# A change to a kernel

A Trainium2 kernel in Tile for eight cores. Each change is traced through the code before it is run; then its result is given, and at the end why.

## The inputs

From the reference program:

~~~python
D_MODEL = 2048
BATCH = 1
SEQ = 256
DEPTH = 2
N_HEADS = 16
HEAD_DIM = 128
N_KV_HEADS = 4
Q_GROUP = N_HEADS // N_KV_HEADS
ATT_WIDTH = N_HEADS * HEAD_DIM
KV_WIDTH = N_KV_HEADS * HEAD_DIM
MOBA_BLOCK = 256
MOBA_TOPK = 3
Q_CHUNK = 128
SWA_WINDOW = 128
SWA_BLOCK = 128
NUM_BUCKETS = 32
MAX_DISTANCE = 128
D_FF = 5504
CONV_WIDTH = 3
N_A_LAYERS = DEPTH // 2
N_B_LAYERS = DEPTH - N_A_LAYERS
ALPHA = (2.0 * DEPTH) ** 0.25
BETA = (8.0 * DEPTH) ** -0.25
LN_EPS = 1e-5
NEG = -1e30
kernel_name = "yoco_moba_swa_convffn_deepnorm"
_drawn_inputs = setup_float32
def setup_float32(seed: int = 0) -> dict:
    key = jax.random.key(0)
    ks = jax.random.split(key, 16)
    f32 = jnp.float32
    nrm = lambda k, shape, s: jax.random.normal(k, shape, f32) * s
    x = nrm(ks[0], (BATCH, SEQ, D_MODEL), 1.0)
    rel_bias = nrm(ks[1], (NUM_BUCKETS, N_HEADS), 0.5)
    qkv_scale = jnp.concatenate([jnp.ones((2 * ATT_WIDTH,), f32), jnp.full((ATT_WIDTH,), BETA, f32)])
    moba_w_qkv = nrm(ks[2], (N_A_LAYERS, D_MODEL, 3 * ATT_WIDTH), D_MODEL ** -0.5) * qkv_scale
    moba_w_o = nrm(ks[3], (N_A_LAYERS, ATT_WIDTH, D_MODEL), BETA * ATT_WIDTH ** -0.5)
    kv_scale = jnp.concatenate([jnp.ones((KV_WIDTH,), f32), jnp.full((KV_WIDTH,), BETA, f32)])
    swa_w_kv = nrm(ks[4], (D_MODEL, 2 * KV_WIDTH), D_MODEL ** -0.5) * kv_scale
    swa_w_q = nrm(ks[5], (N_B_LAYERS, D_MODEL, ATT_WIDTH), D_MODEL ** -0.5)
    swa_sinks = nrm(ks[6], (N_B_LAYERS, N_HEADS), 1.0)
    swa_w_o = nrm(ks[7], (N_B_LAYERS, ATT_WIDTH, D_MODEL), BETA * ATT_WIDTH ** -0.5)
    ffn_w_up = nrm(ks[8], (DEPTH, D_MODEL, 2 * D_FF), D_MODEL ** -0.5)
    ffn_conv_w = nrm(ks[9], (DEPTH, CONV_WIDTH, 2 * D_FF), CONV_WIDTH ** -0.5)
    ffn_conv_b = nrm(ks[10], (DEPTH, 2 * D_FF), 0.01)
    ffn_w_down = nrm(ks[11], (DEPTH, D_FF, D_MODEL), BETA * D_FF ** -0.5)
    ln_g = 1.0 + nrm(ks[12], (DEPTH, 2, D_MODEL), 0.02)
    ln_b = nrm(ks[13], (DEPTH, 2, D_MODEL), 0.02)
    return {"x": x, "rel_bias": rel_bias, "moba_w_qkv": moba_w_qkv, "moba_w_o": moba_w_o,
            "swa_w_kv": swa_w_kv, "swa_w_q": swa_w_q, "swa_sinks": swa_sinks, "swa_w_o": swa_w_o,
            "ffn_w_up": ffn_w_up, "ffn_conv_w": ffn_conv_w, "ffn_conv_b": ffn_conv_b,
            "ffn_w_down": ffn_w_down, "ln_g": ln_g, "ln_b": ln_b}
def setup_float32(seed=0):
    import zlib
    import numpy as np
    out = dict(_drawn_inputs(seed))
    spreads = {}
    factors = {'swa_sinks': 25.728, 'ffn_conv_b': 8.0, 'rel_bias': 2.822, 'swa_w_q': 2.747}
    for name, (base, spread) in spreads.items():
        noise = np.random.default_rng([zlib.crc32(name.encode()), seed]).standard_normal(out[name].shape)
        drawn = base * np.exp(spread * noise) if base else spread * noise
        out[name] = __import__('jax').numpy.asarray(drawn.astype(out[name].dtype))
    for name, factor in factors.items():
        out[name] = (out[name] * factor).astype(out[name].dtype)
    return out
def setup_inputs():
    return {k: jnp.asarray(v).astype(jnp.bfloat16) for k, v in setup_float32(0).items()}
~~~

## The kernel

This version passes the check below. Lines that stand in the diff are not repeated here, as marked.

~~~python
import math
import ml_dtypes
import numpy as np
import concourse.bass as bass
from concourse import mybir
BF = mybir.dt.bfloat16
F32 = mybir.dt.float32
ACT = mybir.ActivationFunctionType
ALU = mybir.AluOpType
AX = mybir.AxisListType
GROUPS = [list(range(8))]
ALL8 = ("core_a", "core_b", "hbm")
D = 2048
KT = 16
HD = 128
DFF = 5504
CH = 688
ALPHA = 4.0 ** 0.25
EPS = 1e-5
NEG = -1e30
SCALE = HD ** -0.5
NV = 384
def input_shard_spec():
    return {
        "rel_bias": (None, ALL8),
        "moba_w_o": (None, ALL8, None),
        "swa_w_q": (None, None, ALL8),
        "swa_sinks": (None, ALL8),
        "swa_w_o": (None, ALL8, None),
        "ffn_w_down": (None, ALL8, None),
    }
def _bucket(n):
    n = max(n, 0)
    if n < 16:
        return n
    big = 16 + int(np.float32(np.log(np.float32(n) / np.float32(16))) / np.float32(math.log(8.0)) * np.float32(16))
    return min(big, 31)
def _onehot():
    oh = np.zeros((33, 2, NV), np.float32)
    for i in range(NV):
        d = 255 - i
        oh[_bucket(d), :, i] = 1.0
        if d < 0:
            oh[32, :, i] = NEG
        if d >= 128:
            oh[32, 1, i] = NEG
    return oh.astype(ml_dtypes.bfloat16)
def kernel(tc, ins, outs):
    nc = tc.nc
    out = outs[0]
    V, S, T, G = nc.vector, nc.scalar, nc.tensor, nc.gpsimd
    ident_d = nc.inline_tensor(np.eye(128, dtype=np.float32).astype(ml_dtypes.bfloat16), name="ident_d")
    bind = np.zeros((128, 128), np.float32)
    for p in range(128):
        bind[p, p % 16::16] = 1.0 / D
    bind_d = nc.inline_tensor(bind, name="bind_d")
    oh_d = nc.inline_tensor(_onehot(), name="oh_d")
    skew_d = nc.dram_tensor("skew_d", [128, 4 * NV], BF, kind="Internal")
    with (
        tc.sbuf_pool(name="wt", bufs=1) as wt,
        tc.sbuf_pool(name="cst", bufs=1) as cst,
        tc.sbuf_pool(name="act", bufs=2) as sb,
        tc.psum_pool(name="ps", bufs=1) as ps,
    ):
        def up_ps(shape, name, dt=F32):
            return ps.tile(shape, dt, tag="up", bufs=3, name=name)
        def dn_ps(shape, name, dt=F32):
            return ps.tile(shape, dt, tag="dn", bufs=2, name=name)
        def at_ps(shape, name, dt=F32):
# ... lines 70 to 75 stand in the diff
                tc.add_manual_dep(
                    ins_.ins, chain[-4].ins.name,
                    mybir.DependencyInfo(mybir.DependencyClass.Sync, mybir.DependencyReason.DATA),
# ... lines 79 to 85 stand in the diff
        nc.scalar.dma_start(out=ident[:], in_=ident_d[:])
        oh = scr1[0:33, 3072:3072 + 2 * NV].rearrange("p (a n) -> p a n", a=2)
        nc.scalar.dma_start(out=oh, in_=oh_d[:])
        rb = cst.tile([33, 2], BF, name="rb")
        nc.scalar.dma_start(out=rb[0:32, :], in_=ins["rel_bias"][:, :])
        bindt = cst.tile([128, 128], F32, name="bindt")
        nc.scalar.dma_start(out=bindt[:], in_=bind_d[:])
# ... lines 93 to 115 stand in the diff
        for hf in range(2):
            r_ = cst.tile([128, 256], BF, name=f"xres{hf}")
            wload(r_[:], x[0, bass.ds(pid * 16 + hf * 128, 16), :].rearrange("t (c f) -> c t f", c=8))
            hres.append(r_)
        gb = cst.tile([128, 8, 256], BF, name="gb")
        for i in range(4):
# ... lines 122 to 128 stand in the diff
                out=crow[3 * l:3 * l + 3, :, :],
                in_=ins["ffn_conv_w"][l].rearrange("j (g f) -> j g f", g=2)[:, :, bass.ds(pid * CH, CH)],
            )
        nc.sync.dma_start(
            out=crow[6:8, :, :],
            in_=ins["ffn_conv_b"].rearrange("l (g f) -> l g f", g=2)[:, :, bass.ds(pid * CH, CH)],
        )
        def load_up(l):
            g = wt.tile([128, KT, CH], BF, tag=f"ug{l}", name=f"upg{l}")
            v = wt.tile([128, KT, CH], BF, tag=f"uv{l}", name=f"upv{l}")
            src = ins["ffn_w_up"][l].rearrange("(k p) f -> p k f", p=128)
# ... lines 140 to 147 stand in the diff
            src = ins["ffn_w_down"][l]
            for k in range(4):
# ... lines 150 to 156 stand in the diff
        wup[0] = load_up(0)
        wdn[0] = load_down(0)
# ... lines 159 to 247 stand in the diff
                    T.matmul(vp[:], lhsT=src(l, hf, k), rhs=wv0[:, k, :], start=k == 0, stop=k == KT - 1)
                else:
                    T.matmul(vp[:], lhsT=wkv1[:, 1, k, :], rhs=src(l, hf, k), start=k == 0, stop=k == KT - 1)
            if l == 0:
                S.copy(vts[l][:, hf, :], vp[:])
# ... lines 253 to 265 stand in the diff
            L = sb.tile([128, 2, 257], F32, tag="L", bufs=1, name="L")
            V.scalar_tensor_tensor(L[:, :, 0:nk], sp[:], SCALE, biast[:, 2 * l:2 * l + 2, 256 - nk:256], ALU.mult, ALU.add)
            if ext:
                V.tensor_copy(L[:, :, nk:nk + 1], sink[:].unsqueeze(2))
            nmx = sb.tile([128, 2], F32, tag="nmx", name="nmx")
            V.tensor_reduce(nmx[:], L[:, :, 0:nk + ext], AX.X, ALU.max, negate=True)
            P = sb.tile([128, 2, 257], BF, tag="P", name="P")
            sm = sb.tile([128, 2], F32, tag="sm", name="sm")
            for h in range(2):
                S.activation(P[:, h, 0:nk + ext], L[:, h, 0:nk + ext], ACT.Exp, bias=nmx[:, h:h + 1], accum_out=sm[:, h:h + 1])
            rs = sb.tile([128, 2], F32, tag="rs", name="rs")
            V.reciprocal(rs[:], sm[:])
# ... lines 278 to 289 stand in the diff
                    v_ = vts[l][:, b, h * 128:(h + 1) * 128] if l == 0 else vts[l][:, b, :]
# ... lines 291 to 322 stand in the diff
            V.tensor_copy(mv[:, 0:2], mp[:])
            V.tensor_tensor(mv[:, 2:3], mv[:, 0:1], mv[:, 0:1], ALU.mult)
# ... lines 325 to 406 stand in the diff
                return ga[0:112, 4, :] if k == 4 else ga[:, k, :]
            def rhs(k, n):
                c = slice(n * 512, (n + 1) * 512)
# ... lines 410 to 432 stand in the diff
~~~

## The check

Each version is built for the chip and then run in the instruction-level simulator with its race detector on. The run must end, and the outputs must be finite and agree with the reference within bounds. A version can fail by a data race, a semaphore race, a deadlock, NaN or inf, wrong values, a read of memory that it has not written, or a refusal by the build. The simulator fills memory that was never written with NaN and refuses most reads of bytes that still belong to an earlier tile. Tile gives a tile its slot at its first write; tiles of one tag take their slots in the order in which the code first writes them, while other ready work may be reordered; a deadlock over slots is found when the kernel is built.

## Change 1, to the kernel above

~~~diff
--- before.py
+++ after.py
@@ -70,6 +70,9 @@
             return ps.tile(shape, dt, tag="att", bufs=3, name=name)
         pid = nc.sync.partition_id()
         chain = []
+        late = []
+        cum = [0.0]
+        eta = {}
         def wload(o, i):
             ins_ = nc.sync.dma_start(out=o, in_=i)
             if len(chain) >= 4:
@@ -79,7 +82,11 @@
                     reason="load pacing",
                 )
             chain.append(ins_)
-            return ins_
+            n = 2
+            for d_ in o.shape:
+                n *= d_
+            cum[0] += n / 0.32e6
+            return 3.6 + cum[0]
         scr0 = wt.tile([128, KT, CH], BF, tag="ug1", name="scr0")[:].rearrange("p k f -> p (k f)")
         scr1 = wt.tile([128, KT, CH], BF, tag="uv1", name="scr1")[:].rearrange("p k f -> p (k f)")
         ident = cst.tile([128, 128], BF, name="ident")
@@ -93,23 +100,23 @@
         x = ins["x"]
         xtok = []
         xa = scr0[:, 0:D]
-        wload(xa[:, 0:1024], x[0, 0:128, 0:1024])
-        wload(xa[:, 1024:2048], x[0, 0:128, 1024:2048])
+        eta["x0a"] = wload(xa[:, 0:1024], x[0, 0:128, 0:1024])
+        eta["x0b"] = wload(xa[:, 1024:2048], x[0, 0:128, 1024:2048])
         xtok.append(xa)
         wqkv = ins["moba_w_qkv"][0].rearrange("(k p) f -> p k f", p=128)
         wq0 = wt.tile([128, KT, 256], BF, tag="wa", name="wq0")
         wk0 = wt.tile([128, KT, 256], BF, tag="wb", name="wk0")
         wv0 = wt.tile([128, KT, 256], BF, tag="wc", name="wv0")
-        for w_, base in ((wq0, 0), (wk0, 2048), (wv0, 4096)):
+        for nm, w_, base in (("q0", wq0, 0), ("k0", wk0, 2048), ("v0", wv0, 4096)):
             for k0 in (0, 8):
-                wload(w_[:, k0:k0 + 8, :], wqkv[:, k0:k0 + 8, bass.ds(pid * 256 + base, 256)])
+                eta[nm] = wload(w_[:, k0:k0 + 8, :], wqkv[:, k0:k0 + 8, bass.ds(pid * 256 + base, 256)])
         xb = scr0[:, D:2 * D]
-        wload(xb, x[0, 128:256, :])
+        eta["x1"] = wload(xb, x[0, 128:256, :])
         xtok.append(xb)
         def load_wo(src, tag, name):
             w = wt.tile([128, 2, D], BF, tag=tag, name=name)
             for h in range(2):
-                wload(w[:, h, :], src[0, h * 128:(h + 1) * 128, :])
+                eta[name] = wload(w[:, h, :], src[0, h * 128:(h + 1) * 128, :])
             return w
         wo0 = load_wo(ins["moba_w_o"], "wo0", "wo0")
         hres = []
@@ -122,7 +129,12 @@
             for j, nm in enumerate(("ln_g", "ln_b")):
                 src = ins[nm][i // 2, i % 2]
                 ap = bass.AP(src.tensor, src.offset, [[256, 8], [0, 16], [1, 256]])
-                nc.scalar.dma_start(out=gb[:, 2 * i + j, :], in_=ap)
+                if i == 0:
+                    wload(gb[:, 2 * i + j, :], ap)
+                else:
+                    late.append((gb[:, 2 * i + j, :], ap))
+        for o_, i_ in late:
+            nc.scalar.dma_start(out=o_, in_=i_)
         crow = scr1[0:8, 0:2 * CH].rearrange("p (a n) -> p a n", a=2)
         for l in range(2):
             nc.sync.dma_start(
@@ -140,8 +152,8 @@
             for c0, cn, ks in ((0, 256, 8), (256, 432, 4)):
                 for w_, base in ((g, 0), (v, DFF)):
                     for k0 in range(0, KT, ks):
-                        wload(w_[:, k0:k0 + ks, c0:c0 + cn], src[:, k0:k0 + ks, bass.ds(pid * CH + base + c0, cn)])
-            return g, v
+                        eta[f"u{l}_{c0}"] = wload(w_[:, k0:k0 + ks, c0:c0 + cn], src[:, k0:k0 + ks, bass.ds(pid * CH + base + c0, cn)])
+            return g, v, wt.tile([128, KT, 128], BF, tag="wr", name=f"rem{l}")
         def load_down(l):
             a = wt.tile([128, 4, D], BF, tag="ug0" if l else "dn0a", name=f"dna{l}")
             b = wt.tile([128, 2, D], BF, tag="uv0" if l else "wc", name=f"dnb{l}")
@@ -150,7 +162,7 @@
                 wload(a[:, k, :], src[k * 128:(k + 1) * 128, :])
             wload(b[0:112, 0, :], src[512:624, :])
             nc.gpsimd.memset(b[0:64, 1, :], 0.0)
-            wload(b[64:128, 1, :], src[624:688, :])
+            eta[f"d{l}"] = wload(b[64:128, 1, :], src[624:688, :])
             return a, b
         wup = [None, None]
         wdn = [None, None]
@@ -159,89 +171,92 @@
         wq1 = wt.tile([128, KT, 256], BF, tag="wa", name="wq1")
         sq = ins["swa_w_q"][0].rearrange("(k p) f -> p k f", p=128)
         for k0 in (0, 8):
-            wload(wq1[:, k0:k0 + 8, :], sq[:, k0:k0 + 8, :])
+            eta["q1"] = wload(wq1[:, k0:k0 + 8, :], sq[:, k0:k0 + 8, :])
         wkv1 = wt.tile([128, 2, KT, HD], BF, tag="wb", name="wkv1")
         skv = ins["swa_w_kv"].rearrange("(k p) f -> p k f", p=128)
         kvh = pid // 2
         for j in range(2):
-            wload(wkv1[:, j, :, :], skv[:, :, bass.ds(kvh * HD + j * 512, HD)])
+            eta["kv1"] = wload(wkv1[:, j, :, :], skv[:, :, bass.ds(kvh * HD + j * 512, HD)])
         wo1 = load_wo(ins["swa_w_o"], "wo0", "wo1")
         wup[1] = load_up(1)
         wdn[1] = load_down(1)
         sink = cst.tile([128, 2], BF, name="sink")
         nc.scalar.dma_start(out=sink[:], in_=ins["swa_sinks"].broadcast_to([128, 2]))
-        V.memset(rb[32:33, :], 1.0)
         rbx = cst.tile([33, 2, 128], BF, name="rbx")
-        V.tensor_copy(rbx[:], rb[:].unsqueeze(2).broadcast_to([33, 2, 128]))
         vrep = scr1[:, 1536:1536 + 4 * NV].rearrange("p (a n) -> p a n", a=4)
-        for l in range(2):
-            for h in range(2):
-                p_ = at_ps([128, NV], "vps")
-                T.matmul(p_[:], lhsT=rbx[:, h, :], rhs=oh[:, l, :], start=True, stop=True)
-                V.tensor_copy(vrep[:, 2 * l + h, :], p_[:])
-        nc.scalar.dma_start(out=skew_d[:, :], in_=vrep.rearrange("p a b -> p (a b)"))
         biast = cst.tile([128, 4, 256], BF, name="biast")
-        for q in range(4):
-            ap = bass.AP(skew_d[:, :].tensor, 127 + q * NV, [[4 * NV - 1, 128], [1, 256]])
-            nc.scalar.dma_start(out=biast[:, q, :], in_=ap)
         scal = cst.tile([128, 11, 8], F32, name="scal")
-        cps = at_ps([128, 11, 8], "cps", BF)
-        for s in range(10):
-            gi, ti = divmod(s, 5)
-            n = 112 if ti == 4 else 128
-            T.transpose(cps[0:n, s, :], crow[:, gi, ti * 128:ti * 128 + n], ident[0:8, 0:8])
-        for gi in range(2):
-            T.transpose(cps[64 * gi:64 * gi + 64, 10, :], crow[:, gi, 624:688], ident[0:8, 0:8])
-        for s0, s1, n in ((0, 4, 128), (4, 5, 112), (5, 9, 128), (9, 10, 112), (10, 11, 128)):
-            V.tensor_copy(scal[0:n, s0:s1, :], cps[0:n, s0:s1, :])
         mhalf = cst.tile([128, 1], F32, name="mhalf")
-        V.memset(mhalf[:], -0.5)
         recv = [cst.tile([128, 8, 256], BF, name=f"recv{h}") for h in range(2)]
         hT = [cst.tile([128, 8, 256], BF, name=f"hT{h}") for h in range(2)]
-        fin = hT
         qTs = [cst.tile([128, 2, 128], BF, name=f"qT{h}") for h in range(2)]
         kTs = [cst.tile([128, 2, 256], BF, name="kT0"), cst.tile([128, 1, 256], BF, name="kT1")]
         vts = [cst.tile([128, 2, 256], BF, name="vt0"), cst.tile([128, 2, 128], BF, name="vt1")]
         ubuf = [cst.tile([128, 11, 130], BF, name=f"ub{h}") for h in range(2)]
         gact = [cst.tile([128, 6, 128], BF, name=f"ga{h}") for h in range(2)]
-        V.memset(ubuf[0][:, :, 0:2], 0.0)
-        for h in range(2):
-            V.memset(gact[h][:], 0.0)
-        V.memset(ubuf[0][:, 4, :], 0.0)
-        V.memset(ubuf[0][:, 9, :], 0.0)
-        xT = []
-        def make_xT(hf):
-            t = scr0[:, (2 + hf) * D:(3 + hf) * D].rearrange("p (k t) -> p k t", k=KT)
-            for b in range(2):
-                p_ = up_ps([128, 8, 128], "xtp", BF)
-                for j in range(8):
-                    k = b * 8 + j
-                    T.transpose(p_[:, j, :], xtok[hf][:, k * 128:(k + 1) * 128], ident[:])
-                if b == 0:
-                    V.tensor_copy(t[:, 0:8, :], p_[:])
-                else:
-                    S.copy(t[:, 8:16, :], p_[:])
-            xT.append(t)
+        xT = [scr0[:, (2 + h) * D:(3 + h) * D].rearrange("p (k t) -> p k t", k=KT) for h in range(2)]
+        U = 0.064
+        def g_setup():
+            yield 0, 0, 0
+            V.memset(rb[32:33, :], 1.0)
+            V.memset(mhalf[:], -0.5)
+            V.memset(ubuf[0][:, :, 0:2], 0.0)
+            for h in range(2):
+                G.memset(gact[h][:], 0.0)
+            V.tensor_copy(rbx[:], rb[:].unsqueeze(2).broadcast_to([33, 2, 128]))
+            yield 0, 1.2, 4.5
+            for l in range(2):
+                for h in range(2):
+                    p_ = at_ps([128, NV], "vps")
+                    T.matmul(p_[:], lhsT=rbx[:, h, :], rhs=oh[:, l, :], start=True, stop=True)
+                    V.tensor_copy(vrep[:, 2 * l + h, :], p_[:])
+            nc.scalar.dma_start(out=skew_d[:, :], in_=vrep.rearrange("p a b -> p (a b)"))
+            for q in range(4):
+                ap = bass.AP(skew_d[:, :].tensor, 127 + q * NV, [[4 * NV - 1, 128], [1, 256]])
+                nc.scalar.dma_start(out=biast[:, q, :], in_=ap)
+            yield 0, 1.0, eta["wo0"] + 1.5
+            cps = at_ps([128, 11, 8], "cps", BF)
+            for i in range(5):
+                n = 112 if i == 4 else 128
+                for gi in range(2):
+                    T.transpose(cps[0:n, 2 * i + gi, :], crow[:, gi, i * 128:i * 128 + n], ident[0:8, 0:8])
+            for gi in range(2):
+                T.transpose(cps[64 * gi:64 * gi + 64, 10, :], crow[:, gi, 624:688], ident[0:8, 0:8])
+            for s0, s1, n in ((0, 8, 128), (8, 10, 112), (10, 11, 128)):
+                V.tensor_copy(scal[0:n, s0:s1, :], cps[0:n, s0:s1, :])
         def src(l, hf, k):
             if l == 0:
                 return xT[hf][:, k, :]
             return hT[hf][:, :, k * 16:(k + 1) * 16]
         def ksrc(hf, k):
             return hT[hf][:, :, k * 16:(k + 1) * 16]
-        def proj(l, hf):
+        done = set()
+        def g_xT(hf):
+            for b in range(2):
+                yield 0, 8 * U, eta["x0a" if b == 0 else "x0b"] if hf == 0 else eta["x1"]
+                p_ = up_ps([128, 8, 128], "xtp", BF)
+                for j in range(8):
+                    k = b * 8 + j
+                    T.transpose(p_[:, j, :], xtok[hf][:, k * 128:(k + 1) * 128], ident[:])
+                V.tensor_copy(xT[hf][:, b * 8:b * 8 + 4, :], p_[:, 0:4, :])
+                S.copy(xT[hf][:, b * 8 + 4:b * 8 + 8, :], p_[:, 4:8, :])
+        def g_proj(l, hf):
             wq = wq0 if l == 0 else wq1
             nk = 2 if l == 0 else 1
             qp = at_ps([128, 2, 128], "qp")
             for h in range(2):
+                yield 0, 16 * U, eta[f"q{l}"]
                 for k in range(KT):
                     T.matmul(qp[:, h, :], lhsT=wq[:, k, h * 128:(h + 1) * 128], rhs=src(l, hf, k), start=k == 0, stop=k == KT - 1)
             S.copy(qTs[hf][:], qp[:])
             kp = at_ps([128, nk, 128], "kp")
             for h in range(nk):
+                yield 0, 16 * U, eta["k0" if l == 0 else "kv1"]
                 for k in range(KT):
                     w_ = wk0[:, k, h * 128:(h + 1) * 128] if l == 0 else wkv1[:, 0, k, :]
                     T.matmul(kp[:, h, :], lhsT=w_, rhs=src(l, hf, k), start=k == 0, stop=k == KT - 1)
             V.tensor_copy(kTs[l][:, :, hf * 128:(hf + 1) * 128], kp[:])
+            yield 0, 16 * nk * U, eta["v0" if l == 0 else "kv1"]
             vp = at_ps([128, nk * 128], "vp")
             for k in range(KT):
                 if l == 0:
@@ -253,13 +268,15 @@
             else:
                 vT = sb.tile([128, 128], BF, tag="vT", name="vT")
                 S.copy(vT[:], vp[:])
-                vtp = at_ps([128, 128], "vtp", BF)
-                T.transpose(vtp[:], vT[:], ident[:])
-                V.tensor_copy(vts[l][:, hf, :], vtp[:])
-        def attn(l, hf):
+                vT_[hf] = vT
+        vT_ = [None, None]
+        def g_attn(l, hf, res):
             nb = hf + 1
             nk = nb * 128
             ext = l
+            if hf:
+                assert ("v", l, 0) in done
+            yield 0, 0.1 * nb, 0
             sp = at_ps([128, 2, nk], "sp")
             for h in range(2):
                 T.matmul(sp[:, h, :], lhsT=qTs[hf][:, h, :], rhs=kTs[l][:, h if l == 0 else 0, 0:nk], start=True, stop=True)
@@ -278,12 +295,20 @@
             P2 = sb.tile([128, 2, 256], BF, tag="P2", name="P2")
             for h in range(2):
                 V.tensor_scalar(P2[:, h, 0:nk], P[:, h, 0:nk], rs[:, h:h + 1], None, ALU.mult)
+            if l == 1:
+                yield 0.3, 0.06, 0
+                vtp = at_ps([128, 128], "vtp", BF)
+                T.transpose(vtp[:], vT_[hf][:], ident[:])
+                V.tensor_copy(vts[l][:, hf, :], vtp[:])
+            done.add(("v", l, hf))
+            yield 2.3 + 0.4 * nb, 0.1 * nb, 0
             tp = at_ps([128, 2, nb, 128], "tp", BF)
             for h in range(2):
                 for b in range(nb):
                     T.transpose(tp[:, h, b, :], P2[:, h, b * 128:(b + 1) * 128], ident[:])
             PT = sb.tile([128, 2, 2, 128], BF, tag="PT", name="PT")
             V.tensor_copy(PT[:, :, 0:nb, :], tp[:])
+            yield 0.6, 0.1 * nb, 0
             op = at_ps([128, 2, 128], "op")
             for h in range(2):
                 for b in range(nb):
@@ -291,32 +316,40 @@
                     T.matmul(op[:, h, :], lhsT=v_, rhs=PT[:, h, b, :], start=b == 0, stop=b == nb - 1)
             oT = sb.tile([128, 2, 128], BF, tag="oT", name="oT")
             S.copy(oT[:], op[:])
-            return oT
-        def contract(cc, sem, hf, lhs, rhs, nkt):
+            res.append(oT)
+        def g_contract(cc, sem, hf, lhs, rhs, ks, e, w0):
             part = sb.tile([128, D], BF, tag="big", name="part")
             inc = 0
             for n in range(4):
+                yield w0 if n == 0 else 0, 4 * len(ks) * U, e
                 p_ = dn_ps([128, 512], "dnp")
-                for k in range(nkt):
-                    T.matmul(p_[:], lhsT=lhs(k), rhs=rhs(k, n), start=k == 0, stop=k == nkt - 1)
-                if n % 2 == 0:
-                    S.copy(part[:, n * 512:(n + 1) * 512], p_[:])
-                else:
-                    V.tensor_copy(part[:, n * 512:(n + 1) * 512], p_[:])
+                for k in ks:
+                    T.matmul(p_[:], lhsT=lhs(k), rhs=rhs(k, n), start=k == ks[0], stop=k == ks[-1])
+                b0 = n * 512
+                S.copy(part[:, b0:b0 + 256], p_[:, 0:256])
+                V.tensor_copy(part[:, b0 + 256:b0 + 512], p_[:, 256:512])
+                if n % 2:
                     c = n // 2
                     inc += cc.remote_dma_broadcast_einops(
                         recv[hf][64 * c:64 * c + 64], part[:, c * 1024:(c + 1) * 1024], remote_sem=sem,
                         rearrange="R (S t) (c f) -> S (c t) R f", sizes=dict(c=4),
                     )
             cc.wait_inc(sem, inc, acquire=[recv[hf][:]])
-        def norm(cc, sem, hf, ln, last):
+        def g_norm(cc, sem, hf, ln, last):
+            yield 2.9, 0, 0
+            rv = recv[hf]
+            t4 = sb.tile([128, 4, 256], BF, tag="t4", bufs=1, name="t4")
+            V.tensor_tensor(t4[:], rv[:, 0:4, :], rv[:, 4:8, :], ALU.add)
+            t2 = sb.tile([128, 2, 256], BF, tag="t2", bufs=1, name="t2")
+            V.tensor_tensor(t2[:], t4[:, 0:2, :], t4[:, 2:4, :], ALU.add)
             red = sb.tile([128, 256], F32, tag="red", bufs=1, name="red")
-            V.tensor_reduce(red[:], recv[hf][:].rearrange("p r f -> p f r"), AX.X, ALU.add)
-            y = sb.tile([128, 256], F32, tag="y", bufs=1, name="y")
+            V.tensor_tensor(red[:], t2[:, 0, :], t2[:, 1, :], ALU.add)
+            y = sb.tile([128, 256], F32, tag="y", name="y")
             st = sb.tile([128, 2], F32, tag="st", name="st")
             V.scalar_tensor_tensor(y[:], hres[hf][:], ALPHA, red[:], ALU.mult, ALU.add, accum_out=st[:, 0:1])
             sqj = sb.tile([128, 256], BF, tag="sqj", bufs=1, name="sqj")
             S.activation(sqj[:], y[:], ACT.Square, accum_out=st[:, 1:2])
+            yield 2.2, 0.1, 0
             mp = at_ps([128, 2], "mp")
             T.matmul(mp[:], lhsT=bindt[:], rhs=st[:], start=True, stop=True)
             mv = sb.tile([128, 4], F32, tag="mv", name="mv")
@@ -325,82 +358,78 @@
             V.scalar_tensor_tensor(mv[:, 3:4], mv[:, 1:2], EPS, mv[:, 2:3], ALU.add, ALU.subtract)
             rstd = sb.tile([128, 1], F32, tag="rstd", name="rstd")
             G.tensor_tensor(rstd[:], mv[:, 3:4], mhalf[:], ALU.pow)
-            t1 = sb.tile([128, 256], F32, tag="t1", bufs=1, name="t1")
-            V.tensor_scalar(t1[:], y[:], mv[:, 0:1], rstd[:], ALU.subtract, ALU.mult)
-            t2 = t1
-            V.tensor_tensor(t2[:], t1[:], gb[:, 2 * ln, :], ALU.mult)
+            z = sb.tile([128, 256], F32, tag="z", name="z")
+            V.scalar_tensor_tensor(z[:], y[:], mv[:, 0:1], gb[:, 2 * ln, :], ALU.subtract, ALU.mult)
             hb = sb.tile([128, 256], BF, tag="hb", name="hb")
-            V.tensor_tensor(hb[:], t2[:], gb[:, 2 * ln + 1, :], ALU.add)
+            V.scalar_tensor_tensor(hb[:], z[:], rstd[:], gb[:, 2 * ln + 1, :], ALU.mult, ALU.add)
             if last:
-                inc = cc.remote_dma_broadcast_einops(fin[hf][:], hb[:], remote_sem=sem, repeat="R p f -> S p R f")
-                cc.wait_inc(sem, inc, acquire=[fin[hf][:]])
+                inc = cc.remote_dma_broadcast_einops(hT[hf][:], hb[:], remote_sem=sem, repeat="R p f -> S p R f")
+                cc.wait_inc(sem, inc, acquire=[hT[hf][:]])
+                yield 4.5, 0, 0
                 for c in range(8):
                     (nc.sync if c % 2 else nc.scalar).dma_start(
                         out=out[0, hf * 128:(hf + 1) * 128, c * 256:(c + 1) * 256].rearrange("(r t) f -> t r f", t=16),
-                        in_=fin[hf][16 * c:16 * c + 16],
+                        in_=hT[hf][16 * c:16 * c + 16],
                     )
                 return
-            hf32 = sb.tile([128, 256], F32, tag=f"hr{hf}", bufs=1, name="hf32")
-            G.tensor_tensor(hf32[:], t2[:], gb[:, 2 * ln + 1, :], ALU.add)
-            hres[hf] = hf32
+            yield 1.9, 0.15, 0
             tp = at_ps([128, 2, 128], "ltp", BF)
             for j in range(2):
                 T.transpose(tp[:, j, :], hb[:, j * 128:(j + 1) * 128], ident[:])
             snd = sb.tile([128, 256], BF, tag="snd", name="snd")
-            V.tensor_copy(
-                snd[:].rearrange("p (c j t) -> p j c t", c=8, j=2),
-                tp[:].rearrange("p j (c t) -> p j c t", c=8),
-            )
+            sv = snd[:].rearrange("p (c j t) -> p j c t", c=8, j=2)
+            tv = tp[:].rearrange("p j (c t) -> p j c t", c=8)
+            V.tensor_copy(sv[:, 0], tv[:, 0])
+            S.copy(sv[:, 1], tv[:, 1])
             inc = cc.remote_dma_broadcast_einops(hT[hf][:], snd[:], remote_sem=sem, repeat="R p f -> S p R f")
             cc.wait_inc(sem, inc, acquire=[hT[hf][:]])
-        def ffn_up(l, hf):
-            g, v = wup[l]
+            hf32 = sb.tile([128, 256], F32, tag=f"hr{hf}", bufs=1, name="hf32")
+            V.scalar_tensor_tensor(hf32[:], z[:], rstd[:], gb[:, 2 * ln + 1, :], ALU.mult, ALU.add)
+            hres[hf] = hf32
+            yield 3.0, 0, 0
+        def g_up(l, hf):
+            g, v, rm = wup[l]
             ub = ubuf[hf]
             ga = gact[hf]
-            wc = lambda s, j, n=128, p0=0: scal[p0:p0 + n, s, 3 * l + j:3 * l + j + 1]
-            bc = lambda s, n=128, p0=0: scal[p0:p0 + n, s, 6 + l:7 + l]
-            if hf == 1:
-                V.tensor_copy(ub[:, :, 0:2], ubuf[0][:, :, 128:130])
-            for grp in ((0, 5, 1, 6), (2, 7, 3, 8), (4, 9, 10)):
-                p_ = up_ps([128, 4, 128], "upp")
-                for i, s in enumerate(grp):
-                    w_ = g if s < 5 else v
-                    ti = s % 5
-                    n = 112 if ti == 4 else 128
+            wc = lambda s, j, n: scal[0:n, s, 3 * l + j:3 * l + j + 1]
+            bc = lambda s, n: scal[0:n, s, 6 + l:7 + l]
+            for i in (0, 1, 2, 3, 5, 4):
+                n = 112 if i == 4 else 128
+                slots = (2 * i, 2 * i + 1) if i < 5 else (10,)
+                if hf == 0 and i == 3:
+                    assert l == 0 or ("up", 0, 1) in done
+                    V.tensor_copy(rm[:, :, 0:64], g[:, :, 624:688])
+                    V.tensor_copy(rm[:, :, 64:128], v[:, :, 624:688])
+                p_ = up_ps([128, 2, 128], "upp")
+                for j, s in enumerate(slots):
+                    yield 0, 16 * U, eta[f"u{l}_0"] if i < 2 else eta[f"u{l}_256"] + (0.7 if i == 5 else 0)
                     for k in range(KT):
-                        if s == 10:
-                            lh = None
-                        else:
-                            lh = w_[:, k, ti * 128:ti * 128 + n]
-                        if s == 10:
-                            T.matmul(p_[0:64, i, :], lhsT=g[:, k, 624:688], rhs=ksrc(hf, k), start=k == 0, stop=k == KT - 1)
-                        else:
-                            T.matmul(p_[0:n, i, :], lhsT=lh, rhs=ksrc(hf, k), start=k == 0, stop=k == KT - 1)
-                    if s == 10:
-                        for k in range(KT):
-                            T.matmul(p_[64:128, i, :], lhsT=v[:, k, 624:688], rhs=ksrc(hf, k), start=k == 0, stop=k == KT - 1)
-                for i, s in enumerate(grp):
-                    n = 112 if s in (4, 9) else 128
-                    S.copy(ub[0:n, s, 2:130], p_[0:n, i, :])
-                cv = {}
-                for s in grp:
-                    n = 112 if s in (4, 9) else 128
-                    t = sb.tile([128, 128], BF, tag=f"cv{s}", bufs=1, name=f"cv{s}")
-                    V.tensor_scalar(t[0:n], ub[0:n, s, 2:130], wc(s, 2, n), bc(s, n), ALU.mult, ALU.add)
+                        lh = rm[:, k, :] if i == 5 else (g, v)[j][:, k, i * 128:i * 128 + n]
+                        T.matmul(p_[0:n, j, :], lhsT=lh, rhs=ksrc(hf, k), start=k == 0, stop=k == KT - 1)
+                s0, s1 = slots[0], slots[-1] + 1
+                if hf == 1:
+                    assert ("up", l, 0, i) in done
+                    V.tensor_copy(ub[0:n, s0:s1, 0:2], ubuf[0][0:n, s0:s1, 128:130])
+                elif l == 1:
+                    assert ("up", 0, 1, i) in done
+                S.copy(ub[0:n, s0:s1, 2:130], p_[0:n, 0:len(slots), :])
+                cv = []
+                for j, s in enumerate(slots):
+                    t = sb.tile([128, 128], BF, tag=f"cv{j}", name="cv")
+                    S.activation(t[0:n], p_[0:n, j, :], ACT.Identity, scale=wc(s, 2, n), bias=bc(s, n))
                     V.scalar_tensor_tensor(t[0:n], ub[0:n, s, 1:129], wc(s, 1, n), t[0:n], ALU.mult, ALU.add)
                     V.scalar_tensor_tensor(t[0:n], ub[0:n, s, 0:128], wc(s, 0, n), t[0:n], ALU.mult, ALU.add)
-                    cv[s] = t
-                for s in grp:
-                    if s == 10:
-                        gl = sb.tile([128, 128], BF, tag="gl", name="gl")
-                        S.activation(gl[64:128], cv[s][0:64], ACT.Gelu_apprx_tanh)
-                        V.tensor_tensor(ga[64:128, 5, :], cv[s][64:128], gl[64:128], ALU.mult)
-                    elif s < 5:
-                        n = 112 if s == 4 else 128
-                        gl = sb.tile([128, 128], BF, tag="gl", name="gl")
-                        S.activation(gl[0:n], cv[s][0:n], ACT.Gelu_apprx_tanh)
-                        V.tensor_tensor(ga[0:n, s, :], cv[s + 5][0:n], gl[0:n], ALU.mult)
-        def ffn_down(cc, sem, l, hf):
+                    cv.append(t)
+                gl = sb.tile([128, 128], BF, tag="gl", name="gl")
+                if i == 5:
+                    S.activation(gl[64:128], cv[0][0:64], ACT.Gelu_apprx_tanh)
+                    V.tensor_tensor(ga[64:128, 5, :], cv[0][64:128], gl[64:128], ALU.mult)
+                else:
+                    S.activation(gl[0:n], cv[0][0:n], ACT.Gelu_apprx_tanh)
+                    V.tensor_tensor(ga[0:n, i, :], cv[1][0:n], gl[0:n], ALU.mult)
+                done.add(("up", l, hf, i))
+            done.add(("up", l, hf))
+        def g_down(cc, sem, l, hf):
             a, b = wdn[l]
             ga = gact[hf]
             def lhs(k):
@@ -410,23 +439,54 @@
                 if k < 4:
                     return a[:, k, c]
                 return b[0:112, 0, c] if k == 4 else b[:, 1, c]
-            contract(cc, sem, hf, lhs, rhs, 6)
-        def wo(cc, sem, l, hf, oT):
+            yield from g_contract(cc, sem, hf, lhs, rhs, (0, 1, 2, 3, 5, 4), eta[f"d{l}"], 1.5)
+        def g_wo(cc, sem, l, hf, oT):
             w = wo0 if l == 0 else wo1
-            contract(cc, sem, hf, lambda k: oT[:, k, :], lambda k, n: w[:, k, n * 512:(n + 1) * 512], 2)
+            yield from g_contract(cc, sem, hf, lambda k: oT[:, k, :], lambda k, n: w[:, k, n * 512:(n + 1) * 512], (0, 1), eta[f"wo{l}"], 0.6)
+        prio = [3, 1, 0]
+        def g_stream(cc, hf, sems):
+            yield from g_xT(hf)
+            for l in range(2):
+                prio[hf] = 5 - hf
+                yield from g_proj(l, hf)
+                res = []
+                yield from g_attn(l, hf, res)
+                yield from g_wo(cc, next(sems), l, hf, res[0])
+                prio[hf] = 7 - hf
+                yield from g_norm(cc, next(sems), hf, 2 * l, False)
+                prio[hf] = 1 - hf
+                yield from g_up(l, hf)
+                prio[hf] = 3 - hf
+                yield from g_down(cc, next(sems), l, hf)
+                prio[hf] = 7 - hf
+                yield from g_norm(cc, next(sems), hf, 2 * l + 1, l == 1)
+        def merge(gens):
+            pe = 0.0
+            pend = []
+            for i, g_ in enumerate(gens):
+                pend.append([i, 0.0, next(g_)])
+            while pend:
+                best = None
+                for p_ in pend:
+                    i, end, (w_, d_, m_) = p_
+                    rdy = max(end + w_, m_)
+                    st_ = max(rdy, pe) if d_ else rdy
+                    key = (max(st_, pe) if st_ <= pe else st_, -prio[i])
+                    if best is None or key < best[0]:
+                        best = (key, p_, st_)
+                _, p_, st_ = best
+                d_ = p_[2][1]
+                if d_:
+                    pe = st_ + d_
+                p_[1] = st_ + d_
+                try:
+                    p_[2] = next(gens[p_[0]])
+                except StopIteration:
+                    pend.remove(p_)
         with tc.collective(
             replica_groups=GROUPS, shared_outs=[t[:] for t in (*recv, *hT)], sems=16
         ) as cc:
-            sems = iter(cc.sems)
-            for l in range(2):
-                for hf in range(2):
-                    if l == 0:
-                        make_xT(hf)
-                    proj(l, hf)
-                    oT = attn(l, hf)
-                    wo(cc, next(sems), l, hf, oT)
-                    norm(cc, next(sems), hf, 2 * l, False)
-                for hf in range(2):
-                    ffn_up(l, hf)
-                    ffn_down(cc, next(sems), l, hf)
-                    norm(cc, next(sems), hf, 2 * l + 1, l == 1)
+            sl = list(cc.sems)
+            E_ = mybir.EngineType
+            with tc.manual_schedule(engines={E_.PE, E_.Activation, E_.DVE, E_.Pool}):
+                merge([g_stream(cc, 0, iter(sl[:8])), g_stream(cc, 1, iter(sl[8:])), g_setup()])
~~~

### Trace

1. The hunks, in order.
 - `wload` now returns an estimated arrival time, and `eta` collects those times. `late`, `cum` are Python only.
 - `gb` rows for `i == 0` move to the sync queue; the other six stay on scalar.
 - `load_up` also returns a new `wt` tile, tag "wr", [128,16,128] bf16, one slot.
 - Setup becomes `g_setup`; the slot order of `cps`/`scal` becomes 2i+gi; the `gact` memset moves to Pool.
 - Projection, attention, contraction, norm, up and down become generators. `part` is evacuated by S and V in halves. `norm` uses bf16 `t4`, `t2`, and new `z`. `cv` tags drop to two.
 - `merge` interleaves two streams and setup inside `tc.manual_schedule`. Semaphores split into `sl[:8]` and `sl[8:]`.

2. Space, in bytes per partition.
 - `wt`: four of 22016 (88064), dn0a 16384, wa/wb/wc 24576, wo0 8192, wr 4096; total 141312.
 - `cst`: ident 256, rb 4, bindt 512, xres 1024, gb 4096, sink 4, rbx 512, biast 2048, scal 352, mhalf 4, recv 8192, hT 8192, qT 1024, kT 1536, vt 1536, ubuf 5720, gact 3072; total 38084.
 - `act`: L 2056, nmx/sm/rs 48, P 2056, P2 2048, PT 2048, vT 512, oT 1024, part 8192, t4 2048, t2 1024, red 1024, y 2048, st 16, sqj 512, mv 32, rstd 8, z 2048, hb 1024, snd 1024, hr 2048, cv 1024, gl 512; total 32376.
 - Sum 211772. Rounding each tile up to 32 bytes adds about 484, giving 212256. The Trainium skill's SBUF page gives about 208 KiB usable, which is 212992. It fits by a few hundred bytes, provided nothing else reserves SBUF.

3. PSUM: tags up 3, dn 2, att 3 make eight banks. `upp` is [128,2,128] fp32, 1024 bytes; `sp` at nk=256 is 2048. All fit one bank.

4. Can slots deadlock once the streams interleave? `qp` and `kp` are held across yields, at most one per stream, so a new att tile meets at most one tile held by the other stream. `upp` behaves the same under up with three slots. `dnp` is written and evacuated between two yields. `part`, `oT`, `P2`, `vT`, `y`, `st`, `z`, `rstd`, `hb` have two slots and one holder per stream. `t4`, `t2`, `red`, `sqj`, `L` have one slot but are consumed without a yield. `hr{hf}` is rewritten only after its stream read the old one in `V.scalar_tensor_tensor(y[:], hres[hf][:], ...`. Each needed release is earlier in the written order.

5. Does `rm` hold data before it is read? Copies at `hf == 0 and i == 3` fill 0:64 and 64:128 for all 16 k. The order (0,1,2,3,5,4) puts i=5 later. Stream 1 reaches i=5 only after `assert ("up", l, 0, i) in done` for i=3, so the copies come first. `rem1` overwrites the slot after `("up", 0, 1) in done`, past the last read of `rem0`. Closed.

6. Slots in `scal`: i=0 gives 0,1; i=3 gives 6,7; i=4 gives 8,9 with n=112; i=5 gives 10, gate rows in 0:64 and value rows in 64:128, the same order as `rm`. Copies cover 0:8 and 10 at 128 partitions, 8:10 at 112. `wc` and `bc` read 0:n. Closed.

7. `ubuf` for hf=0 keeps zero columns 0:2; hf=1 copies columns 128:130 under the assertion for that i, and layer 1 overwrites only after `("up", 0, 1, i)`. Removing the memsets of old slots 4 and 9 leaves partitions 112:128 of slots 8 and 9 unwritten beyond the zero columns, yet every access uses 0:n. `gact[...,5]` rows 0:64 stay zero and meet the zeroed rows of `b`.

8. Does `merge` place setup before its users? The first setup item has ready time 0. x0a arrives at 3.6+0.82=4.42, so `g_xT` runs one block to about 4.93; the bias item (4.5) then beats x0b (5.24). The cps item is ready at about 21.5; `wo0` arrives near 20, and four contraction chunks plus norm delays put the first up item near 33, with PE gaps between. `scal` and `biast` are therefore written first.

9. Can an assertion fire? Stream 1 waits for x1, 1.6 after v0, then five projection chunks; stream 0 needs only its v chunk and `sp` to set `("v",0,0)`. For layer 1 the loads before `u1_0` sum to about 60 or more, and stream 0 must pass down, norm, projection, attention, wo and norm, while stream 1 uses the PE for up. The order is estimated rather than fully replayed, but the margins look wide.

10. PSUM collisions: `S.copy(part[..], p_[:, 0:256])` beside `V.tensor_copy(... p_[:, 256:512])` share a bank, as do the halves of `xtp` and `ltp`. The Trainium skill's PSUM page makes even read against read a collision. Tile tracks banks and serialises any two engines on one bank within a tensor. Closed.

11. Accumulation: j=0 and j=1 of `upp` are complete groups in turn; a later `start` clears bits, not data. The contraction uses ks[0]=0 and ks[-1]=4, so start and stop fit the new order.

12. Operands: `S.activation(t[0:n], p_[0:n, j, :], ACT.Identity, scale=..., bias=...)` takes per-partition fp32 operands and a PSUM input, which the skill's ScalarE page allows. Pool touches only SBUF, among it `gact`, `mv`, `mhalf`, `rstd`.

13. Norm algebra: ((y-mean)*g)*rstd+b equals the old form. `t4` and `t2` round to bf16 twice, then the last add is fp32; the error is of bf16 size.

14. Semaphores: each stream takes wo, norm, down, norm for two layers, eight in all; the contraction waits on the sum of two increments. Remote writes to `recv[hf]` follow a received `hT[hf]`, which every core sends after reading `recv[hf]`. Remote writes to `hT[hf]` follow partials from every core, which follow its reads. Moving `hf32` after the send leaves that intact, since it reads only `z`, `rstd` and `gb`.

15. Can loads form a cycle? up1 reuses scr0 and scr1, whose last users are layer-0 projection, the bias item and cps; dn1 reuses ug0/uv0 after up of layer 0. Nothing before those points needs these loads. The `nc.gpsimd.memset(b[0:64, 1, :], 0.0)` of layer 1 is written before the manual block and waits for uv0, which needs Pool's `pow`. It would deadlock only if it were pinned ahead of the block. The printed lines put it outside the `with`, so it can be placed when ready; the exact rule is not printed.

16. Forecast: no definite fault emerged. Remaining risks are the Pool memset, the margin of a few hundred bytes and an assertion in `merge`. The riskiest new access is the read of `rm` by stream 1, closed by `assert ("up", l, 0, i) in done` at i=3. A pass is expected.

Verdict before the run: it passes the check (chance of passing: 72 in 100).

### Result

The version passed the check.

## Why change 1 passed

A near version read memory that it had not written, or went out of bounds:

~~~text
concourse.bass_interp.WorkerFailure: Worker process crashed during simulation: 1 (exit code 1), 2 (exit code 1), 3 (exit code 1), 4 (exit code 1), 5 (exit code 1), 7 (exit code 1), 8 (exit code 1)
Worker 1 raised RuntimeError: Attempt to read data for sbuf tensor rem0_162 (id: 20) accessed memory that's uninitialized
(The other workers' errors are in this exception's `raised`, and on stderr.)
~~~

From that version to this one:

~~~diff
--- before.py
+++ after.py
@@ -225,11 +225,4 @@
             for s0, s1, n in ((0, 8, 128), (8, 10, 112), (10, 11, 128)):
                 V.tensor_copy(scal[0:n, s0:s1, :], cps[0:n, s0:s1, :])
-            for l in range(2):
-                yield 0, 0, eta[f"u{l}_256"] + (3.0 if l == 0 else 0)
-                g, v, rm = wup[l]
-                while l > 0 and not ("up", 0, 1) in done:
-                    yield 1.0, 0, 0
-                V.tensor_copy(rm[:, :, 0:64], g[:, :, 624:688])
-                V.tensor_copy(rm[:, :, 64:128], v[:, :, 624:688])
         def src(l, hf, k):
             if l == 0:
@@ -404,4 +397,8 @@
                 n = 112 if i == 4 else 128
                 slots = (2 * i, 2 * i + 1) if i < 5 else (10,)
+                if hf == 0 and i == 3:
+                    assert l == 0 or ("up", 0, 1) in done
+                    V.tensor_copy(rm[:, :, 0:64], g[:, :, 624:688])
+                    V.tensor_copy(rm[:, :, 64:128], v[:, :, 624:688])
                 p_ = up_ps([128, 2, 128], "upp")
                 for j, s in enumerate(slots):
@@ -413,5 +410,5 @@
                 if hf == 1:
                     assert ("up", l, 0, i) in done
-                    V.tensor_copy(ub[:, s0:s1, 0:2], ubuf[0][:, s0:s1, 128:130])
+                    V.tensor_copy(ub[0:n, s0:s1, 0:2], ubuf[0][0:n, s0:s1, 128:130])
                 elif l == 1:
                     assert ("up", 0, 1, i) in done
~~~

The easiest break is the new tile `rm`: the i=5 matmul reads `rm[:, k, :]`, so its copies must be emitted earlier. `V.tensor_copy(rm[:, :, 0:64], g[:, :, 624:688])` and its partner now stand in `g_up` at `hf == 0 and i == 3`. The order `(0, 1, 2, 3, 5, 4)` makes stream 0 reach i=5 later, and `assert ("up", l, 0, i) in done` fails at i=3 unless stream 0's i=3 was written before, so stream 1's i=5 comes later too.

In the near version the copies were a setup item at `eta["u0_256"] + 3.0`, about 41.4, while the i=5 reads were ready at +0.7, about 39.1. Replaying `merge` by its estimates, the PE is busy without a gap from about 35.2, and i=2 and i=3 of stream 0 run from about 39.4 to 43.6. Once 41.4 has passed, `merge` compares both items at `pe`, and `-prio[i]` prefers the stream (1) to setup (0). The reads were then written first, so no earlier write existed for Tile to order them after. The message names `rem0_162`, which only the i=5 matmuls read; in the replay stream 0's come first. The rule comes from the code and the message.

The `ub` copy of that version was a second fault of the kind, not run: at i=4 it read partitions 112:128 of `ubuf[0]` columns 128:130, which `S.copy(ub[0:n, ...])` never writes. The `[0:n]` slices close it here.

On a chip. No chip run of this version is shown, and a pass in the simulator leaves that open.

The trace in hindsight. The forecast was right, and step 5 decided it, with step 7 for `ubuf`.

Step 9 is false in "the loads before `u1_0` sum to about 60 or more": they total about 17.1 MB, 53.5 in the code's units; 60.0 includes `u1_0`'s own loads, whose `eta` is about 63.6. Its conclusion survives. Step 8's first up item "near 33" comes at about 35.2 when `merge` is replayed; the cps item is still placed earlier, at about 26.8.

Step 2's sum, 212256 with a few hundred bytes spare, recounts correctly. Steps 8 and 9 rested on estimated times, and step 15 on a guess about where the layer-1 Pool memset is placed. The result settles these doubts: the space fits, the assertions hold and no deadlock occurs. The trace named no definite second fault.

To carry over. When a hand-made merge decides the order in which generators emit code, place the write of a shared tile in the same generator before its first read, or guard other readers with an assertion; time estimates and priorities alone do not guarantee it.
